# A change to a kernel

A Trainium2 kernel in raw Bass. Each change is traced through the code before it is run; then its result is given, and at the end why.

## The inputs

From the reference program:

~~~python
D_MODEL = 1024
BATCH = 1
SEQ = 128
DEPTH = 1
DEC_BATCH = 1
DEC_SEQ = 512
PAST_LEN = 128
GRID_W = 64
HEAD_DIM = 64
N_Q_HEADS = 8
N_KV_HEADS = 2
GQA_GROUP = N_Q_HEADS // N_KV_HEADS
D_ATTN = N_Q_HEADS * HEAD_DIM
D_KV = N_KV_HEADS * HEAD_DIM
RWKV_HEAD = 64
N_RWKV_HEADS = 8
D_RWKV = N_RWKV_HEADS * RWKV_HEAD
DECAY_LORA = 32
AAA_LORA = 32
GATE_LORA = 96
D_RWKV_IN = 3 * D_RWKV + 2 * DECAY_LORA + 2 * AAA_LORA + GATE_LORA
D_IN = D_ATTN + 2 * D_KV + D_RWKV_IN
D_MIX = D_ATTN + D_RWKV
RWKV_SPLITS = [D_RWKV, 2 * D_RWKV, 3 * D_RWKV, 3 * D_RWKV + 2 * DECAY_LORA, 3 * D_RWKV + 2 * DECAY_LORA + 2 * AAA_LORA]
N_GROUPS = 4
EXPERTS_PER_GROUP = 4
N_EXPERTS = N_GROUPS * EXPERTS_PER_GROUP
TOP_K_FINE = 2
D_EXPERT = 512
Q_BLOCK = 128
ROPE_THETA = 10000.0
NORM_EPS = 1e-6
GN_EPS = 64e-5
DECAY_SCALE = 0.6065306597
kernel_name = 'hymba_gqa_rwkv7_hmoe_diffusion_step'
~~~

The reference program's inputs, by name, type and shape:

~~~text
x_prompt: float32 [1, 128, 1024]
x_sample: float32 [1, 512, 1024]
cache_k: float32 [1, 1, 128, 2, 64]
cache_v: float32 [1, 1, 128, 2, 64]
state_rwkv: float32 [1, 1, 2, 8, 64, 64]
c: float32 [1, 1024]
c_ctx: float32 [1024]
w_mod: float32 [1, 1024, 6144]
b_mod: float32 [1, 6144]
norm1_g: float32 [1, 1024]
norm2_g: float32 [1, 1024]
w_in: float32 [1, 1024, 2528]
mu_shift: float32 [1, 2, 1760]
q_norm_g: float32 [1, 64]
k_norm_g: float32 [1, 64]
w0: float32 [1, 2, 512]
w_lora_up: float32 [1, 2, 32, 512]
a0: float32 [1, 2, 512]
a_lora_up: float32 [1, 2, 32, 512]
g_lora_up: float32 [1, 96, 512]
k_k: float32 [1, 512]
k_a: float32 [1, 512]
r_k: float32 [1, 8, 64]
ln_x_g: float32 [1, 512]
ln_x_b: float32 [1, 512]
w_out: float32 [1, 1024, 1024]
router_c: float32 [1, 1024, 4]
router_c_b: float32 [1, 4]
router_f: float32 [1, 1024, 16]
router_f_b: float32 [1, 16]
exp_gate: float32 [1, 16, 1024, 512]
exp_up: float32 [1, 16, 1024, 512]
exp_down: float32 [1, 16, 512, 1024]
~~~

## The kernel

This version passes the check below. Parts that the changes do not touch are left out, as marked.

~~~python
from contextlib import ExitStack
import numpy as np
import concourse.bass as bass
from concourse import mybir
F32 = mybir.dt.float32
I32 = mybir.dt.int32
ACT = mybir.ActivationFunctionType
ALU = mybir.AluOpType
AX = mybir.AxisListType
P = 128
D = 1024
KT = D // P
T_CTX, T_LAT = 128, 512
T = T_CTX + T_LAT
NTT = T // P
# ... lines 16 to 21 left out
D_RWKV = 512
NC4 = D_RWKV // P
# ... lines 24 to 26 left out
C = 64
NCH = T // C
DS = 0.6065306597
NG, EPG, NE = 4, 4, 16
FE = 512
QROWS = 32
CAPQ = (4, 3, 5, 2, 2, 4, 2, 2, 4, 3, 3, 3, 3, 4, 2, 2)
FIXED = (1, 0)
RANK_OF = (14, 15, 0, 8, 9, 1, 10, 11, 2, 4, 5, 6, 7, 3, 12, 13)
NR = sum(CAPQ) // 4
NOV = 12
SPARE_ROW = NE * T
# ... lines 39 to 43 left out
def _const_cols():
    at = 0
    for name, n in (("ident", P), ("sel", 2 * P), ("istack", C), ("upto", 2 * P), ("blockones", P),
                    ("spare", P), ("eye32", 32), ("eye16", 256),
# ... lines 48 to 56 left out
def const_table():
# ... lines 58 to 79 left out
    put("eye16", np.broadcast_to(np.eye(16).reshape(1, 256), (P, 256)))
# ... lines 81 to 110 left out
        self.eng, self.sem, self.n = eng, sem, 0
# ... lines 112 to 115 left out
def build(nc, x_prompt, x_sample, cache_k, cache_v, state_rwkv, c, c_ctx, w_mod, b_mod, norm1_g, norm2_g, w_in,
# ... lines 117 to 120 left out
    with ctx:
        phase_sems = []
        def sem(name):
            one = nc.alloc_semaphore(name)
            phase_sems.append(one)
            return one
        top = [0]
        arena = ctx.enter_context(nc.sbuf_tensor("arena", [P, 53000], F32))
        ps = ctx.enter_context(nc.psum_tensor("ps", [P, 8, 512], F32))
        def view(at, *shape):
            n = int(np.prod(shape))
            assert at + n <= 53000, (at, n)
            v = arena[:, at:at + n]
            if len(shape) == 1:
                return v
            names = "abcdef"[:len(shape)]
            return v.rearrange("p (%s) -> p %s" % (" ".join(names), " ".join(names)), **dict(zip(names, shape)))
# ... lines 138 to 142 left out
        def cst(name, *shape):
            a, n = _CONST[name]
            v = const[:, a:a + n]
            if len(shape) < 2:
                return v
            names = "abcdef"[:len(shape)]
            return v.rearrange("p (%s) -> p %s" % (" ".join(names), " ".join(names)), **dict(zip(names, shape)))
        ident, istack, ones, blockones = cst("ident"), cst("istack"), cst("ones"), cst("blockones")
        stricttri = cst("stricttri")
        eye32 = cst("eye32")
        mask_s = view(_CONST["bsel"][0], 2, 2, 2 * C)
        rope_c, rope_s = cst("rope_c", 4, HD), cst("rope_s", 4, HD)
        upto = cst("upto", 2, P)
        nsel, bsel, sel = cst("nsel"), cst("bsel", NTT, P), cst("sel", 2, P)
# ... lines 157 to 161 left out
        LORA_AT = top[0]
        lora_w = take(D_RWKV)
        take(D_RWKV)
        lora_a = take(D_RWKV)
        take(D_RWKV)
        glora = take(D_RWKV)
# ... lines 168 to 170 left out
        pc_all = take(2, NC4, NCH)
# ... lines 172 to 179 left out
        over_i = ctx.enter_context(nc.sbuf_tensor("over_i", [P, 1 + 2 * NOV], I32))
# ... lines 181 to 187 left out
        xg_d = nc.dram_tensor("gathered_tokens", (SPARE_ROW + P, D), F32, kind="Internal").ap()
        yg_d = nc.dram_tensor("expert_outputs", ((NR + NOV) * P, D), F32, kind="Internal").ap()
        mod_d = nc.dram_tensor("mod_scratch", (2, 4 * D), F32, kind="Internal").ap()
        MIX_SUMS_END = R + 4 * T + T + PAST + 8 * NC4 * T + 2 * NTT * D_RWKV + 24 * P + T + 120
        at = R
        xs = view(at, NTT, D); at += NTT * D
        shift1 = view(at, 2, D); gain1 = view(at + 2 * D, 2, D); at += 4 * D
        ring = view(at, 3, KT, 512); at += 3 * KT * 512
        hT = view(at, KT, T); at += KT * T
        htmp = view(at, 2, D); at += 2 * D
        raw = view(at, 2, T + 4); at += 2 * (T + 4)
        cond = view(at, 2, 2, KT); at += 4 * KT
        modrow = view(at, 2, 512); at += 1024
# ... lines 201 to 206 stand in the diff
        order1 = [(("mod", 0), 0), (("mod", 1), 1), (("mod", 2), 2), (("mod", 3), 0), (("qkv", 0), 1), (("qkv", 1), 2),
                  (("rw", 3), 0), (("rw", 0), 1), (("mod2", 0), 2), (("mod2", 1), 0), (("rw", 1), 2), (("mod2", 2), 0),
                  (("mod2", 3), 1), (("rw", 2), 0), (("mod2", 4), 1), (("mod2", 5), 2), (("mod2", 6), 1), (("mod2", 7), 2)]
        slots, turn_in_slot, held_by = {}, {}, {}
        for what, slot in order1:
            earlier = [w_ for w_ in slots if slots[w_] == slot]
            slots[what], turn_in_slot[what], held_by[what] = slot, len(earlier) + 1, earlier[-1] if earlier else None
        ORDER_MOD = (2, 3, 0, 1)
        def chunk_of(what):
# ... lines 216 to 242 left out
        g1bc = view(CB + NET * T + 2048, D)
        at = max(at, MIX_SUMS_END)
        mrow2 = view(at, 2, 512); at += 1024
        g2row = view(R + 4608, 512)
        gain_rows = cst("gain_rows")
        lora_in, gate_in = rws[:, 12, :], rws[:, 13, :]
        lw_in = view(CB + NET * T + NCH * NC4 * C, T)
        ksq = view(R + NTT * D + 640, NC4, T)
        rk40 = view(LORA_AT + 3 * D_RWKV, P)
# ... lines 252 to 255 left out
        qn = view(R + NTT * D, NTT, 640)
        sq = qn
        hss, hrs = view(R + NTT * D + 3200, NTT, 10), view(R + NTT * D + 3250, NTT, 10)
        sq_ok, hss_ok, hstd_ok, qn_ok, kc_out, tq_mm, tq_ok = (sem(n) for n in (
            "sq_ok", "hss_ok", "hstd_ok", "qn_ok", "kc_out", "tq_mm", "tq_ok"))
        assert at <= 53000, at
# ... lines 262 to 283 left out
        with nc.Block() as block:
            @block.sync
            def _(sp):
                for n, (what, slot) in enumerate(order1):
# ... lines 288 to 290 left out
                        if kind == "mod":
                            sp.wait_ge(modrow_mm, j + 1)
                        elif kind == "qkv":
                            sp.wait_ge(qkv_mm, 2 * NTT)
                        elif kind == "rw":
                            sp.wait_ge(rw_mm, 2 + 4 * ((j + 1) % 4))
                        else:
                            sp.wait_ge(mod2_mm, j + 1)
                    sp.dma_start(ring[:, slot, :, 0:w], src).then_inc(ld_ring[slot], 16)
# ... lines 300 to 305 stand in the diff
                sp.wait_ge(qn_ok, 1)
                sp.dma_start(new_cache_v[0, 0].rearrange("s h d -> s (h d)"), vv[:, 0, :]).then_inc(st_cv, 16)
                sp.dma_start(new_cache_k[0, 0].rearrange("s h d -> s (h d)"), qn[:, 0, 512:640]).then_inc(kc_out, 16)
                for g in range(2):
                    sp.wait_ge(row_ok, g + 1)
                    for cc in range(2):
                        sp.dma_start(mod_d[cc, 2048 * g:2048 * (g + 1)].rearrange("(j n) -> j n", n=512),
                                     mrow2[4 * cc:4 * cc + 4, g, :]).then_inc(st_row[g], 16)
                sp.wait_ge(st_cv, 16)
                sp.wait_ge(kc_out, 16)
            @block.gpsimd
# ... lines 317 to 322 stand in the diff
                for z in range(2):
                    pool.dma_start(lora_w[64 * z:64 * z + 32, :], w_lora_up[0, z]).then_inc(ld_small, 16)
                    pool.dma_start(lora_w[64 * z + 32:64 * z + 33, :], w0[0, z].unsqueeze(0)).then_inc(ld_small, 16)
                    for g in range(2):
                        pool.dma_start(lora_a[64 * g + 32 * z:64 * g + 32 * z + 32, :], a_lora_up[0, z]).then_inc(ld_small, 16)
                for g in range(2):
                    for cc in range(2):
                        pool.dma_start(brow2[4 * cc:4 * cc + 4, g, :], b_mod[0, 2048 * (1 + g):2048 * (2 + g)].rearrange(
                            "(j n) -> j n", n=512)).then_inc(ld_brow[g], 16)
# ... lines 332 to 429 left out
            def _(dve):
# ... lines 431 to 448 left out
                def scaled(tt):
# ... lines 450 to 452 left out
                    dve.tensor_scalar(ssq[:, one], ssq[:, one], 1.0 / D, EPS, ALU.mult, ALU.add).then_inc(var_ok, 1)
# ... lines 454 to 488 left out
                ch(dve.tensor_reduce(hss.rearrange("p a b -> p (a b)"), sq.rearrange("p a (h d) -> p (a h) d", d=HD), AX.X, ALU.add))
# ... lines 490 to 492 left out
                def turned_heads(tt):
# ... lines 494 to 497 left out
                    ch(dve.tensor_tensor(r1, qk[:, tt, :].rearrange("p (h d) -> p h d", d=HD),
                                         hrs[:, tt, :].unsqueeze(2).to_broadcast([P, 10, HD]), ALU.mult))
                    if tt == 0:
                        for g in range(2):
                            dve.tensor_tensor(q_out[:, g], r1[:, 4 * g:4 * g + 4], gq.unsqueeze(1).to_broadcast([P, 4, HD]), ALU.mult)
                        dve.tensor_tensor(xh[:, 8:10], r1[:, 8:10], gk.unsqueeze(1).to_broadcast([P, 2, HD]), ALU.mult).then_inc(qn_ok, 1)
                        dve.wait_ge(qn_ok, 1)
                        return
                    dve.tensor_tensor(xh[:, 0:8], r1[:, 0:8], gq.unsqueeze(1).to_broadcast([P, 8, HD]), ALU.mult)
                    ch(dve.tensor_tensor(xh[:, 8:10], r1[:, 8:10], gk.unsqueeze(1).to_broadcast([P, 2, HD]), ALU.mult))
                    cosb = rope_c[:, tt - 1, :].unsqueeze(1).to_broadcast([P, 10, HD])
# ... lines 509 to 512 left out
                    for k in range(4):
                        ins = dve.tensor_tensor(o4[:, :, k, :], x4[:, :, k ^ 1, :],
                                                s4[:, k, :].unsqueeze(1).to_broadcast([P, 10, 16]), ALU.mult)
# ... lines 516 to 557 left out
            def _(pe):
# ... lines 559 to 638 left out
                for n, e in enumerate(E_ORDER):
# ... lines 640 to 656 left out
                        reduce_rows(ROW_AT[n])
                    for J in MOD2_AT.get(n, ()):
                        mod2(J)
        CHM = R + 4 * T + T + PAST
        chm = view(CHM, 2, NCH, NC4, 4, C)
        at = CHM + 8 * NC4 * T
        sigT = view(at, 2, NTT, D_RWKV)
        prob_c, probT_c = view(at, 2, 4, P), view(at + 8 * P, 2, 4, P); at += 2 * NTT * D_RWKV
        probT = view(at, 2, 2, 6, P); at += 2 * 2 * 6 * P
# ... lines 666 to 673 stand in the diff
        A_, R_, B_, K_ = range(4)
        def side_of(z, j):
# ... lines 676 to 682 stand in the diff
             "wl_mm", "sigw_ok", "al_mm", "siga_ok", "kf_ok", "cs_mm", "exps_ok", "bk_ok", "a_ok", "ops_done", "st_bo"))
        (xs_mm, cmax_ok, cexp_ok, cnorm_ok, ct_mm, ct_ok, cpv_mm, s_mm, max_ok, exp_ok, inv_ok, pt_mm, pt_ok, pv_mm, ev_ok, at_ok,
         dve2) = (sem(n) for n in (
             "ctx_s_mm", "ctx_max_ok", "ctx_exp_ok", "ctx_norm_ok", "ctx_turn_mm", "ctx_turn_ok", "ctx_pv_mm", "s_mm", "max_ok",
             "exp_ok", "inv_ok", "pt_mm", "pt_ok", "pv_mm", "ev_ok", "at_ok", "dve2"))
        st_aT = [sem("st_attn0"), sem("st_attn1")]
        NLAT = NTT - 1
        PAIRS2 = [(L, j) for L in range(NLAT) for j in range(4)]
        NP2 = len(PAIRS2)
# ... lines 692 to 703 left out
        def divisors_with(i, g):
            return NP2 - 1 if (i, g) == (NP2 - 1, 1) else i - 1 if g == 0 else -1
        def divisors(i):
            return probT[:, (i + 1) % 2, 0, 5] if i + 1 < NP2 else probT[:, i % 2, 1, 5]
# ... lines 708 to 714 left out
        STEPS = NCH
        NHEAD = 2 * NC4
        def chunk_at(z, s):
            f, n = (0, N_CTX) if s < N_CTX else (N_CTX, NCH - N_CTX)
# ... lines 719 to 724 left out
        def diagonal(v):
            return v.rearrange("p (b x) -> p b x", b=2)[:, :, 0:512].rearrange("p b (i j) -> p b i j", i=16)[:, :, :, 0:16]
# ... lines 727 to 741 left out
        def solve(dve, ch, lo, hi):
            O = diagonal(Of)
            for i in range(lo, hi):
                pr = prod[:, :, 0:i, 0:i]
                column = Msf.rearrange("p (b x) -> p b x", b=2)[:, :, i:32 * i:32]
                ch(dve.tensor_tensor(pr, column.unsqueeze(2).to_broadcast([P, 2, i, i]),
                                     O[:, :, 0:i, 0:i].rearrange("p b j c -> p b c j"), ALU.mult))
                ch(dve.tensor_reduce(O[:, :, i, 0:i], pr, AX.X, ALU.add))
        MX0, MS0, OF0, PROD0 = (CB + n for n in (0, 1024, 2080, 3136))
        SOLVE_END = CB + 3648
        assert SOLVE_END <= CB + 8 * T
        Mx, Msf, Of, prod = view(MX0, 32, 32), view(MS0, 2 * 528), view(OF0, 2 * 528), view(PROD0, 2, 16, 16)
        EARLY = 11
        first_mm, first_out, ld_mask = sem("first_diag_mm"), sem("first_diag_ok"), sem("ld_mask")
        ROUND = ((0, 1, 2), (3, 4))
        PV = 6
# ... lines 758 to 775 stand in the diff
            @block.tensor
            def _(pe):
                def decay_logits(tt):
                    if tt == 0:
                        pe.wait_ge(tanh_ok, 3)
                        pe.wait_ge(ones_row, 2)
                    if tt >= 2:
                        pe.wait_ge(sigw_ok, 2 * tt - 2)
                    for z in range(2):
                        r_ = slice(64 * z, 64 * z + 33)
# ... lines 786 to 824 left out
                def running_sums(n, p):
                    c4, z = n // 2, 1 - n % 2
                    if n + p == 0:
                        pe.wait_ge(siga_ok, 2 * NC4)
                    else:
                        pe.wait_ge(exps_ok, 2 * n + p)
                    for i, tt in enumerate(ROUND[p]):
                        mm = pe.matmul(ps[:, 7, i * P:(i + 1) * P], sigT[:, z, tt, c4 * P:(c4 + 1) * P], upto[:, z], start=True, stop=True)
                    mm.then_inc(cs_mm, 1)
# ... lines 834 to 845 left out
                def ctx_scores(g):
                    if g == 0:
                        pe.wait_ge(exps_ok, 4 * NC4)
                    else:
                        pe.wait_ge(cexp_ok, 4)
                    for j in range(4):
                        mm = pe.matmul(ps[:, 7, j * P:(j + 1) * P], group(qT, g)[:, j, 0:P], group(kT, g)[:, 0:P], start=True, stop=True)
                    mm.then_inc(xs_mm, 1)
                def turn(i, g):
# ... lines 855 to 863 left out
                    if k >= 0:
                        pe.wait_ge(inv_ok, k + 1)
                        for y in range(2):
                            mm = pe.matmul(ps[64 * y:64 * y + 64, 5, P:2 * P], rinv[:, 2 * k + y:2 * k + y + 1].to_broadcast([P, HD]), ident,
# ... lines 868 to 887 left out
                    spread_norm(c4)
                decay_logits(4)
                for c4 in range(NC4):
                    rate_logits(c4)
                scores(0)
                running_sums(0, 0)
                running_sums(0, 1)
                for i in range(NP2):
                    turn(i, 0)
# ... lines 897 to 911 stand in the diff
                pe.wait_ge(pt_ok, 2 * NP2)
                for g in range(2):
                    for j in range(4):
                        mm = pe.transpose(ps[:, 4 + g, j * P:(j + 1) * P], prob_c[:, g, j], ident)
                mm.then_inc(ct_mm, 1)
                values(NP2 - 1)
                pe.wait_ge(ct_ok, 1)
                for g in range(2):
                    mm = pe.matmul(ps[64 * g:64 * g + 64, 7, :], vv[:, 0, HD * g:HD * g + HD], probT_c[:, g].rearrange("p j t -> p (j t)"),
# ... lines 921 to 923 left out
            def _(act):
# ... lines 925 to 941 left out
                def exps(n, p):
                    c4, z = n // 2, 1 - n % 2
                    act.wait_ge(cs_mm, 2 * n + p + 1)
                    if n >= 2 and p == 0:
                        act.wait_ge(ops_done, n - 1)
# ... lines 947 to 952 left out
                def ctx_exps(g):
                    act.wait_ge(cmax_ok, g + 1)
                    for j in range(4):
                        m = 32 + 4 * g + j
                        act.activation(prob_c[:, g, j], ps[:, 7, j * P:(j + 1) * P], ACT.Exp, bias=negmax[:, m:m + 1],
                                       accum_out=rsum[:, m:m + 1]).then_inc(cexp_ok, 1)
                def exponent(i, g):
# ... lines 960 to 963 left out
                    act.activation(prob[:, g], score_banks(g), ACT.Exp, bias=negmax[:, n:n + 1],
# ... lines 965 to 970 left out
                    tiles = 6 if divisors_with(i, g) >= 0 else 5
                    act.activation(probT[:, i % 2, g, 0:tiles].rearrange("p y t -> p (y t)"), whole(4, tiles * P), ACT.Copy).then_inc(pt_ok, 1)
                def attn_store(tt, n):
                    act.dma_start(attn_d.rearrange("p (a t) -> p a t", a=4)[:, :, tt * P:(tt + 1) * P], attnT[n % 2]).then_inc(st_aT[n % 2], 16)
                for tt in range(NTT):
                    values_turned(tt)
                for k in range(2 * NTT):
                    decays(k)
                for c4 in range(NC4):
# ... lines 980 to 985 stand in the diff
                act.wait_ge(bo_ok, NC4)
                act.dma_start(bonus_d, rws[:, 8:12, :].rearrange("p a t -> p (a t)")).then_inc(st_bo, 16)
                for i in range(NP2):
                    turned(i, 0)
                    if 1 <= i < NP2 - 1:
                        exps((i + 1) // 2, (i + 1) % 2)
                    if i + 1 < NP2:
                        exponent(i + 1, 0)
                    turned(i, 1)
                    if i + 1 < NP2:
                        exponent(i + 1, 1)
                    if i in (0, 2, 4):
                        key_factors(1 + i // 2)
# ... lines 999 to 1009 stand in the diff
                attn_store(NLAT, NLAT - 1)
                act.wait_ge(cpv_mm, 1)
                act.wait_ge(st_aT[0], 32)
                act.activation(attnT[0], ps[:, 7, :].rearrange("p (j t) -> p j t", t=P), ACT.Copy).then_inc(at_ok, 1)
                act.wait_ge(at_ok, 1)
                attn_store(0, NLAT)
                act.wait_ge(st_bo, 16)
                act.wait_ge(st_aT[0], 48)
                act.wait_ge(st_aT[1], 32)
            @block.vector
            def _(dve):
# ... lines 1021 to 1034 left out
                def product(n, k):
# ... lines 1036 to 1044 left out
                    elif k == 2:
                        dve.wait_ge(exps_ok, 2 * n + 2)
                        dve.wait_ge(bk_ok, 2 * n + 1)
                        if n:
                            dve.wait_ge(ops_done, n)
# ... lines 1050 to 1054 left out
                            dve.tensor_tensor(a3[:, :, 1:C], k3[:, :, 1:C], e3[:, :, 0:C - 1], ALU.mult).then_inc(a_ok, 1)
                    elif k == 3:
                        dve.tensor_tensor(B__, B__, ei, ALU.mult)
                    elif k == 4:
                        dve.wait_ge(bk_ok, 2 * n + 2)
                        dve.tensor_tensor(K__, K__, ei, ALU.mult)
                    else:
                        dve.wait_ge(a_ok, n + 1)
                        dve.tensor_tensor(R__, R__, by_chunk(rws[:, c4, :]), ALU.mult).then_inc(ops_done, 1)
                def maximum(i, g):
# ... lines 1065 to 1070 stand in the diff
                def divided(i):
                    L, j = PAIRS2[i]
                    if j == 0 and L >= 2:
                        dve.wait_ge(st_aT[L % 2], 16 * (L // 2))
                    dve.wait_ge(pv_mm, i + 1)
                    dve.wait_ge(pt_ok, min(2 * i + 3, 2 * NP2))
                    dve.tensor_tensor(attnT[L % 2][:, j], ps[:, PV, j * P:(j + 1) * P], divisors(i), ALU.mult).then_inc(ev_ok, 1)
                weighted_keys(0)
                weighted_keys(1)
# ... lines 1080 to 1085 left out
                maximum(0, 0)
                maximum(0, 1)
                for i in range(NP2):
                    product(i // 2, 3 * (i % 2))
                    inverted(i)
                    if i >= 2:
                        divided(i - 2)
                    if i + 1 < NP2:
                        maximum(i + 1, 0)
# ... lines 1095 to 1116 stand in the diff
                nc.clear_and_free_semaphores(phase_sems)
        YACC = CHM + 8 * NC4 * T
# ... lines 1119 to 1125 stand in the diff
                if zone[0] + n <= zone[1]:
                    zone[0] += n
                    return view(zone[0] - n, *shape)
            raise AssertionError((n, zones))
        G = [place_tile(2, 2 * NC4, 2 * C) for _ in range(2)]
        KB = [place_tile(2, NC4, P) for _ in range(2)]
        UV = [place_tile(2, NHEAD, C) for _ in range(2)]
        Mxs = [Mx, view(YACC + 3 * NHEAD * C, 32, 32), Mx]
        T1, T2 = [place_tile(32, 32) for _ in range(2)], [place_tile(32, 32) for _ in range(2)]
# ... lines 1135 to 1141 left out
        pcm = place_tile(2, NC4, NCH, 2)
# ... lines 1143 to 1183 left out
        shift2, gate1, gain2 = (view(CHM + n * CHUNK, 2, D) for n in (8, NCH, NCH + 2))
        attnX, bonus2 = view(CHM + (NCH + 4) * CHUNK, NC4, T), view(CHM + (NCH + 7) * CHUNK, NC4, T)
# ... lines 1186 to 1201 left out
        with nc.Block() as block:
            @block.sync
            def _(sp):
                assert steps_until(1, 0, 2) <= 2 and steps_until(0, 0, 4) <= 4
                assert steps_until(1, 7, NCH) <= 6 and steps_until(1, 4, 7) <= 8
                for s in range(2, STEPS):
# ... lines 1208 to 1219 left out
                        elif s in (4, 5):
                            wout_piece(sp, 4 * (s - 4) + 1 + k)
                        else:
                            a4 = k if s in (6, 8) else 3
                            to, src, got = (bonus2, bonus_d, ld_bo) if s < 8 else (attnX, attn_d, ld_at)
                            sp.dma_start(to[:, a4], src[:, a4 * T:(a4 + 1) * T]).then_inc(got, 16)
                    if s == 3:
                        sp.wait_ge(so_ok, 1)
                        for z in range(2):
# ... lines 1229 to 1235 stand in the diff
                    if s >= 2:
                        pool.wait_ge(y_mm, s - 1)
                    u = UV[s % 2]
                    if s:
                        pool.wait_ge(u_zero, 2 * s)
                    for w in range(2):
                        for jh in range(2):
                            c_ = chunk_at(w ^ jh, s)
                            heads = rows(vt, c_ % 2)[:, c_ // 2].rearrange("q p j n -> q (p j) n")
# ... lines 1245 to 1255 left out
            def _(pe):
# ... lines 1257 to 1267 left out
                def inner(s):
# ... lines 1269 to 1272 left out
                    for p in range(2):
                        for j in range(NC4):
                            h = p * NC4 + j
                            for z in range(2):
                                X = (T1 if z == 0 else T2)[g % 2]
                                for b in range(2):
                                    q = at_block(z, b, j)
                                    mm = pe.matmul(ps[q:q + 32, BINNER, h * 32:(h + 1) * 32],
                                                   block32(G[s % 2], z, b, j)[:, z, h, 32 * b:32 * b + 32],
                                                   block32(X, z, b, j)[:, :, p * 16 + e * 4 + j], start=True, stop=True)
# ... lines 1283 to 1472 left out
            def _(dve):
                ch = Chain(dve, dve4)
                def turn_diag(g):
                    dve.wait_ge(m_ok, 2 * g - (0 if len(GROUPS[g]) == 4 else 1))
                    ch(dve.transpose(Msf[:, 0:1024], Mxs[g].rearrange("p c m -> p (c m)")))
                    dve.nop().then_inc(ms_ok, 1)
                def turn_back(g, half):
# ... lines 1480 to 1483 left out
                    flat = Of[:, 0:1024]
# ... lines 1485 to 1488 left out
                def masked(s, z):
                    dve.wait_ge(g_mm[z], s + 1)
                    dve.tensor_tensor(G[s % 2][:, z].rearrange("q (i y) n -> q i (y n)", y=2),
                                      ps[:, 2 * z:2 * z + 2, :].rearrange("q b (x n) -> q (b x) n", x=2),
                                      mask_s[:, z].rearrange("q y n -> q (y n)").unsqueeze(1).to_broadcast([P, NC4, 4 * C]), ALU.mult).then_inc(g_ok[z], 1)
                def z_out(s):
                    dve.wait_ge(w4_mm, s + 1)
                    dve.tensor_tensor(Zc, ps[:, BINNER, 0:256].rearrange("q (h n) -> q h n", n=32),
                                      eye32.unsqueeze(1).to_broadcast([P, NHEAD, 32]), ALU.add).then_inc(z4_ok, 1)
                def by_head(v):
                    return v.rearrange("q j (p n) -> q j p n", p=2)
                solve(dve, ch, EARLY, 13)
                masked(0, 0)
                solve(dve, ch, 13, 15)
                masked(0, 1)
                solve(dve, ch, 15, 16)
# ... lines 1505 to 1515 left out
                for s in range(STEPS):
                    more = s + 1 < STEPS
                    g, at = 1 + s // 4, s % 4
                    if s < 8:
                        if at == 0:
                            turn_diag(g)
                        solve(dve, ch, *((1, 5), (7, 11), (12, 14), (15, 16))[at])
# ... lines 1523 to 1529 left out
                    if s < 8:
                        if at < 3:
                            solve(dve, ch, *((5, 7), (11, 12), (14, 15))[at])
# ... lines 1533 to 1536 left out
                    if more:
                        z_out(s + 1)
                        for z in range(2):
                            S0, S1 = state_in(s)[:, z], state_out(s)[:, z]
                            sn = ps[:, BSN + z, :].rearrange("q (j n) -> q j n", j=NC4)
                            pc_ = pcm[:, z, :, chunk_at(z, s), :].unsqueeze(3).to_broadcast([P, NC4, 2, C])
# ... lines 1543 to 1557 left out
        rwT, yn = view(CB, NC4, T), view(CB + HALF, NCH, NC4, C)
        catT = [attnX, rwT]
        WOUT = CHM
        h2 = [view(P + D, D), view(P, D), view(CB + HALF + 2 * D, D), view(CB + HALF + D, D), view(CB + HALF, D)]
        XS = 53000 - NTT * D
        xs2 = view(XS, NTT, D)
        gate2 = view(XS - 2 * D, 2, D)
        RING, PIECE = XS - 2 * D - 9 * KT * FE, KT * FE
        h2T = view(CB + HALF + 3 * D, 2, 4, P)
        def h2T_of(tt, k4):
            return h2T[:, tt % 2] if k4 else rwT[:, :, tt * P:(tt + 1) * P]
        assert YACC + NCH * NC4 * C <= XS - 2 * D and RING >= CB + HALF
        wg = [view(RING + j * PIECE, KT, FE) for j in (1, 7, 5)]
        wu = [view(RING + j * PIECE, KT, FE) for j in (2, 3, 6)]
        wd = [view(RING + j * PIECE, 4, D) for j in (8, 4, 0)]
        assert CB + HALF + 4 * D <= RING + PIECE and CB + 2 * HALF <= RING + PIECE and RING + 3 * PIECE <= CHM
        assert CHM + 2 * KT * 512 <= RING + 6 * PIECE and CHM + (NCH + 4) * CHUNK + HALF <= RING + 8 * PIECE
# ... lines 1575 to 1586 left out
        xg = [view(P, D), view(CB + D, D)]
        SEGS = [[] for _ in range(NR)]
# ... lines 1589 to 1596 left out
        def load_rows(eng, r):
            for n, c0, q0, nq in SEGS[r]:
                if n < len(FIXED):
                    src = xg_d[FIXED[n] * T + QROWS * q0:FIXED[n] * T + QROWS * (q0 + nq), :]
                else:
                    src = xg_d[bass.ds(row_at(eng, n) + QROWS * q0, QROWS * nq), :]
# ... lines 1603 to 1605 left out
        lv = [LORA_AT]
        def small_view(*shape):
            v = view(lv[0], *shape)
            lv[0] += int(np.prod(shape))
            assert lv[0] <= LORA_AT + 4 * D_RWKV
            return v
        gmean, gvar = small_view(NCH * NC4), small_view(NCH * NC4)
# ... lines 1613 to 1624 left out
        plan_f, over_f = small_view(2, NE), small_view(1 + 2 * NOV)
# ... lines 1626 to 1639 left out
        with nc.Block() as block:
            @block.sync
            def _(sp):
# ... lines 1643 to 1646 left out
                for a, i in enumerate((2, 1)):
                    for cc in range(2):
                        sp.dma_start(mod_cols[:, a, cc, :], mod_d[cc, D * i:D * (i + 1)].rearrange("(k p) -> p k", p=P),
                                     allow_slow_non_contiguous=True).then_inc(ld_cols, 16)
                for i, dst, done in ((2, gain2, ld_m2), (1, shift2, ld_m2), (3, gate2, ld_g2b)):
                    for cc in range(2):
                        sp.dma_start(dst[:, cc, :], mod_d[cc, D * i:D * (i + 1)].partition_broadcast(P)).then_inc(done, 16)
# ... lines 1654 to 1663 left out
            def _(pool):
                for b, (t0, t1) in enumerate(BATCHES):
                    pool.wait_ge(slot_ok, b + 1)
                    for tt in range(t0, t1):
                        for r in range(2):
                            pool.indirect_dma_start(
                                out=xg_d, out_offset=bass.IndirectOffsetOnAxis(ap=slot_i[:, r * NTT + tt:r * NTT + tt + 1], axis=0),
# ... lines 1671 to 1838 left out
            def _(dve):
                ch = Chain(dve, dve5)
                def bc(v, n):
                    return v.unsqueeze(2).to_broadcast([P, v.shape[1], n])
                def tile_of(v, tt):
                    return v[:, 2 * tt:2 * tt + 2].rearrange("p a b c -> p (a b) c")
                def centre(tt):
                    ya, gm = tile_of(yacc, tt), gmean[:, 8 * tt:8 * tt + 8]
                    ch(dve.tensor_reduce(gm, ya, AX.X, ALU.add))
                    ch(dve.tensor_scalar(gm, gm, 1.0 / C, None, ALU.mult))
                    dve.tensor_tensor(ya, ya, bc(gm, C), ALU.subtract).then_inc(gm_ok, 1)
                def spread(tt):
                    gv = gvar[:, 8 * tt:8 * tt + 8]
                    dve.wait_ge(gsq_ok, tt + 1)
                    ch(dve.tensor_reduce(gv, tile_of(yn, tt), AX.X, ALU.add))
# ... lines 1854 to 1871 left out
                def routing_weights():
                    dve.wait_ge(ld_cols, 64)
                    for cc in range(2):
                        ins = dve.tensor_tensor(shift_w[:, cc], router, mod_cols[:, 1, cc].unsqueeze(2).to_broadcast([P, KT, NG + NE]), ALU.mult)
                    ins.then_inc(rw_ok, 1)
                    for cc in range(2):
                        ins = dve.tensor_tensor(route_w[:, cc], router, mod_cols[:, 0, cc].unsqueeze(2).to_broadcast([P, KT, NG + NE]), ALU.mult)
                    ins.then_inc(rw_ok, 1)
                def base_row():
                    dve.wait_ge(base_mm, 1)
                    both = ps[:, 1, 160:160 + 2 * KT * (NG + NE)].rearrange("p (c k n) -> p c n k", c=2, k=KT)
                    for cc in range(2):
                        ins = dve.tensor_reduce(base[:, cc], both[:, cc], AX.X, ALU.add)
                    ch(ins)
                    ch(dve.tensor_tensor(base, base, rbias.unsqueeze(1).to_broadcast([P, 2, NG + NE]), ALU.add))
# ... lines 1887 to 1899 left out
                def scale_of(tt):
# ... lines 1901 to 1905 left out
                    dve.tensor_scalar(ssq[:, tt:tt + 1], ssq[:, tt:tt + 1], 1.0 / D, EPS, ALU.mult, ALU.add).then_inc(v2_ok, 1)
# ... lines 1907 to 1915 left out
                def first_max(hot, eq, vals, mx, m2):
                    n = vals.shape[1]
                    ch(dve.tensor_reduce(mx, vals, AX.X, ALU.max))
                    ch(dve.tensor_tensor(eq, vals, bc(mx, 4), ALU.is_equal))
                    ch(dve.tensor_tensor(eq, eq, cst("prio").unsqueeze(1).to_broadcast([P, n, 4]), ALU.mult))
                    ch(dve.tensor_reduce(m2, eq, AX.X, ALU.max))
                    ch(dve.tensor_tensor(hot, eq, bc(m2, 4), ALU.is_equal))
                def choose(b, t0, t1):
# ... lines 1924 to 1933 left out
                    picked = ghot[:, ts].unsqueeze(3).to_broadcast([P, n, NG, EPG])
                    ch(dve.tensor_tensor(prod[:, ts].rearrange("p t (g e) -> p t g e", g=NG), by_group, picked, ALU.mult))
                    ch(dve.tensor_reduce(lsel[:, ts], prod[:, ts].rearrange("p t (g e) -> p t e g", g=NG), AX.X, ALU.add))
# ... lines 1937 to 1940 left out
                    for r, hot in ((0, hot1), (1, hot2)):
                        ins = dve.tensor_tensor(E12[:, r, ts].rearrange("p t (g e) -> p t g e", g=NG),
                                                hot[:, ts].unsqueeze(2).to_broadcast([P, n, NG, EPG]), picked, ALU.mult)
                    ch(ins)
                    dve.tensor_tensor(Msum[:, ts], E12[:, 0, ts], E12[:, 1, ts], ALU.add).then_inc(m_ok, 1)
                def place_rows(b, t0, t1):
# ... lines 1947 to 1952 left out
                    ch(dve.tensor_tensor(prod2[:, :, ts], E12[:, :, ts], posn[:, ts].unsqueeze(1).to_broadcast([P, 2, n, NE]), ALU.mult))
                    ch(dve.tensor_reduce(slot_f[:, :, ts], prod2[:, :, ts], AX.X, ALU.add))
# ... lines 1955 to 1984 left out
                ch(dve.tensor_copy(offs[:, 0], cst("expert_row")))
# ... lines 1986 to 2003 left out
                ch(dve.tensor_tensor(cnt, offs[:, NTT], cst("expert_row"), ALU.subtract))
                ch(dve.scalar_tensor_tensor(key, cnt, 16.0, cst("tie"), ALU.mult, ALU.add))
                ch(dve.tensor_tensor(sq, key.unsqueeze(1).to_broadcast([P, NE, NE]), key.unsqueeze(2).to_broadcast([P, NE, NE]), ALU.is_gt))
                ch(dve.tensor_reduce(rank, sq, AX.X, ALU.add))
                ch(dve.tensor_tensor(sq, rank.unsqueeze(1).to_broadcast([P, NE, NE]),
                                     cst("rank_of").unsqueeze(2).to_broadcast([P, NE, NE]), ALU.is_equal))
                ch(dve.tensor_tensor(sq, sq, cst("tile_iota").unsqueeze(1).to_broadcast([P, NE, NE]), ALU.mult))
                ch(dve.tensor_reduce(plan_f[:, 0], sq, AX.X, ALU.add))
                ch(dve.tensor_scalar(plan_f[:, 1], plan_f[:, 0], float(T), None, ALU.mult))
                dve.tensor_copy(plan_i[:, :], plan_f.rearrange("p a n -> p (a n)")).then_inc(table_ok, 1)
        yo, hid, xgT, sg, hidT = view(CB, D), view(CB + 2 * D, FE), view(P + D, KT, P), view(P + 2 * D, FE), view(LORA_AT + 4 * D_RWKV, 4, P)
        assert CB + 2 * D + FE <= RING and P + 2 * D + FE <= _CONST["prio"][0] and lv[0] <= LORA_AT + 4 * D_RWKV
# ... lines 2016 to 2029 left out
        def n_over(eng):
            return eng.value_load(over_i[0:1, 0:1], min_val=0, max_val=NOV)
        with nc.Block() as block:
            @block.sync
            def _(sp):
# ... lines 2035 to 2054 left out
                with sp.If(more > 0):
# ... lines 2056 to 2059 left out
                    with sp.Fori(0, NOV) as j:
# ... lines 2061 to 2069 left out
            def _(pe):
# ... lines 2071 to 2108 left out
                for r in range(1, NR):
                    gate_up(r)
                    if r + 1 < NR:
# ... lines 2112 to 2114 left out
                down(NR - 1)
                pe.wait_ge(over_ok, 1)
                more = n_over(pe)
                with pe.If(more > 0):
                    for one in (o_gm, o_um, o_ym):
                        pe.nop().then_inc(one, 1)
                    pe.wait_ge(yo_a, NR)
                    pe.wait_ge(yo_v, NR)
                    with pe.Fori(0, NOV) as j:
# ... lines 2124 to 2149 left out
            def _(act):
# ... lines 2151 to 2159 left out
                def y_out(r):
# ... lines 2161 to 2166 left out
                    act.dma_start(yg_d[r * P:(r + 1) * P, :], yo).then_inc(y_st, 16)
# ... lines 2168 to 2173 left out
                for r in range(1, NR):
                    sigmoid(r)
                    if r + 1 < NR:
                        x_out(r + 1)
                    if r + 3 < NR:
# ... lines 2179 to 2181 left out
                y_out(NR - 1)
                act.wait_ge(y_st, 16 * NR)
                act.wait_ge(over_ok, 1)
                more = n_over(act)
                with act.If(more > 0):
                    with act.Fori(0, NOV) as j:
                        with act.If(j < more):
                            row = act.value_load(over_i[0:1, bass.ds(j + 1 + NOV, 1)], min_val=0, max_val=SPARE_ROW)
                            act.dma_start(xg[0], xg_d[bass.ds(row, P), :]).then_inc(o_rows, 16)
# ... lines 2191 to 2200 left out
                            act.dma_start(yg_d[bass.ds(j * P + NR * P, P), :], yo).then_inc(o_st, 16)
# ... lines 2202 to 2204 left out
            def _(dve):
                ch = Chain(dve, dve6)
                def wide(v, n):
                    return v.unsqueeze(1).to_broadcast([P, n, v.shape[1]])
                def tall(v, n):
                    return v.unsqueeze(2).to_broadcast([P, v.shape[1], n])
                def lookup(dst, by_expert):
                    ch(dve.tensor_tensor(prod2.rearrange("p r t e -> p (r t) e"), E12.rearrange("p r t e -> p (r t) e"),
                                         wide(by_expert, 2 * NTT), ALU.mult))
                    ch(dve.tensor_reduce(dst.rearrange("p r t -> p (r t)"), prod2.rearrange("p r t e -> p (r t) e"), AX.X, ALU.add))
                def overflow_table():
                    iota = cst("tile_iota")
                    ch(dve.tensor_tensor(sq, tall(rank, NE), wide(iota, NE), ALU.is_equal))
                    ch(dve.tensor_tensor(sq, sq, wide(cst("cap_rows"), NE), ALU.mult))
                    ch(dve.tensor_reduce(capE, sq, AX.X, ALU.add))
                    ch(dve.tensor_tensor(sq, tall(rank, NE), wide(iota, NE), ALU.is_equal))
                    ch(dve.tensor_tensor(sq, sq, wide(cst("out_row"), NE), ALU.mult))
                    ch(dve.tensor_reduce(outE, sq, AX.X, ALU.add))
# ... lines 2223 to 2228 left out
                    hot = sq[:, 0:NOV, :]
                    ch(dve.tensor_tensor(hot, wide(incl, NOV), tall(iota[:, 0:NOV], NE), ALU.is_gt))
                    return hot
                def overflow_rows(hot):
                    iota = cst("tile_iota")
                    late = sq2[:, 0:NOV, :]
                    ch(dve.tensor_tensor(late, wide(ovpos, NOV), tall(iota[:, 0:NOV], NE), ALU.is_le))
                    ch(dve.tensor_tensor(hot, hot, late, ALU.mult))
                    ch(dve.tensor_tensor(late, hot, wide(iota, NOV), ALU.mult))
                    ch(dve.tensor_reduce(over_f[:, 1:1 + NOV], late, AX.X, ALU.add))
                    ch(dve.scalar_tensor_tensor(ovsum, ovpos, -float(P), capE, ALU.mult, ALU.add))
                    ch(dve.tensor_tensor(ovsum, ovsum, cst("expert_row"), ALU.add))
                    ch(dve.tensor_tensor(late, hot, wide(ovsum, NOV), ALU.mult))
                    ch(dve.tensor_reduce(over_f[:, 1 + NOV:], late, AX.X, ALU.add))
                    ch(dve.scalar_tensor_tensor(over_f[:, 1 + NOV:], iota[:, 0:NOV], float(P), over_f[:, 1 + NOV:], ALU.mult, ALU.add))
                    ch(dve.tensor_scalar(over_f[:, 1 + NOV:], over_f[:, 1 + NOV:], float(SPARE_ROW), None, ALU.min))
                    ch(dve.tensor_copy(over_f[:, 0:1], incl[:, NE - 1:NE]))
                    dve.tensor_copy(over_i[:, :], over_f).then_inc(over_ok, 1)
                def result_rows():
                    ch(dve.tensor_tensor(outE, outE, cst("expert_row"), ALU.subtract))
                    ch(dve.tensor_tensor(capE, capE, cst("expert_row"), ALU.add))
                    ch(dve.scalar_tensor_tensor(ovsum, ovpos, float(P), capE, ALU.mult, ALU.subtract))
                    ch(dve.tensor_scalar(ovsum, ovsum, float(NR * P), None, ALU.add))
# ... lines 2252 to 2260 left out
                def weigh(t0, t1):
                    ts = slice(t0, t1)
                    ch(dve.tensor_reduce(gsum[:, ts], expc[:, ts], AX.X, ALU.add))
# ... lines 2264 to 2280 left out
                for r in range(1, NR):
# ... lines 2282 to 2288 left out
                y_out(NR - 1)
                dve.wait_ge(over_ok, 1)
                more = n_over(dve)
                with dve.If(more > 0):
                    with dve.Fori(0, NOV) as j:
# ... lines 2294 to 2301 left out
        yA, yB = view(CB, NTT, D), view(CB + NTT * D, NTT, D)
        got, y7, st7, dve7 = [sem(f"gathered_{tt}") for tt in range(NTT)], sem("y7"), sem("st7"), sem("dve7")
        first7 = sem("first7")
        with nc.Block() as block:
            @block.gpsimd
            def _(pool):
                for tt in range(NTT):
                    for r, dst in enumerate((yA, yB)):
                        pool.indirect_dma_start(
                            out=dst[:, tt, :], out_offset=None, in_=yg_d,
# ... lines 2312 to 2338 left out
_OUTS = [((1, T_CTX, D), 'float32'), ((1, T_LAT, D), 'float32'), ((1, 1, T_CTX, NKV, HD), 'float32'),
# ... lines 2340 to 2357 left out
~~~

## The check

Each version is built for the chip and then run in the instruction-level simulator with its race detector on. The run must end, and the outputs must be finite and agree with the reference within bounds. A version can fail by a data race, a semaphore race, a deadlock, NaN or inf, wrong values, a read of memory that it has not written, or a refusal by the build. The simulator fills memory that was never written with NaN and refuses most reads of bytes that still belong to an earlier tile. The race detector takes semaphore waits and drains, with what follows from them, as order. Queue order serves between TensorE's matmuls and transposes, except in the row-tile case below; on another engine it does not order a compute instruction's write after an earlier compute instruction's read, whatever the distance. It also counts as data races, when nothing orders them, two engines on one PSUM bank and 32-partition quadrant, reads included; two matmuls from different row tiles of one tiling mode into one bank and quadrant; and two Pool instructions in which different Q7 cores both read or both write the same 16 partitions, the cores being counted from each operand's start partition. A wait on an engine's compute instruction covers its earlier compute instructions. Most reads of SBUF or PSUM bytes last written under another tensor's name are refused, padding included.

## Change 1, to the kernel above

~~~diff
--- before.py
+++ after.py
@@ -201,6 +201,13 @@
         brow2 = view(at, 2, 512); at += 1024
         junk = htmp
         kcache = view(at, P); at += P
+        ztile = view(LORA_AT + D_RWKV, 512)
+        z_set, z_done = sem("ztile_set"), nc.alloc_semaphore("zero_done")
+        ZERO_BEHIND = {6: range(0, 7), 7: (7,), 8: (8,), 9: (9,), 10: (10,)}
+        ZERO_LATE = range(11, NE)
+        def zero_region(sp, e, ztile):
+            sp.dma_start(xg_d[e * T:(e + 1) * T, :].rearrange("(p b) (h n) -> p (b h) n", p=P, n=512),
+                         ztile.unsqueeze(1).to_broadcast([P, 2 * NTT, 512])).then_inc(z_done, 16)
         MOD1, NMOD2, NRW = 4, 8, 4
         E_ORDER = [12, 13] + list(range(12))
         MOD2_AT = {3: (0,), 5: (1,), 7: (2,), 9: (3,), 10: (4,), 11: (5,), 12: (6, 7)}
@@ -300,6 +307,10 @@
                     for tt in TOKENS_AFTER.get(n, ()):
                         src_x = x_prompt[0] if tt == 0 else x_sample[0, (tt - 1) * P:tt * P, :]
                         sp.dma_start(xs[:, tt, :], src_x).then_inc(ld_x[tt], 16)
+                    if n == 6:
+                        sp.wait_ge(z_set, 1)
+                    for e in ZERO_BEHIND.get(n, ()):
+                        zero_region(sp, e, ztile)
                     if n == 5:
                         sp.dma_start(const[:, EARLY_CONST:], consts[:, EARLY_CONST:NCONST]).then_inc(ld_const2, 16)
                 sp.wait_ge(kv_ok, NTT)
@@ -317,6 +328,7 @@
             def _(pool):
                 pool.memset(cond32, 0.0).then_inc(cond_zero, 1)
                 pool.memset(raw, 0.0).then_inc(raw_zero, 1)
+                pool.memset(ztile, 0.0).then_inc(z_set, 1)
                 pool.wait_ge(h_ok, 1)
                 for dst, src in small:
                     pool.dma_start(dst, src, allow_slow_non_contiguous=True).then_inc(ld_small, 16)
@@ -666,8 +678,8 @@
         t_ei = [view(at, T), lw_in]; at += T
         t_rk = [t_ei[0], probT.rearrange("p a g y t -> p (a g y t)")[:, 0:T]]
         negmax, rsum, rinv = view(at, 40), view(at + 40, 40), view(at + 80, 40); at += 120
-        zrow = view(53000 - D, D)
-        assert at <= 53000 - D, at
+        zrow = view(53000 - 512, 512)
+        assert at <= 53000 - 512, at
         vt = view(CB + NET * T, NTT, 2, NC4, C)
         attnT = [view(_CONST["rope_c"][0], 4, P), rws[:, 12, 0:4 * P].rearrange("p (j t) -> p j t", t=P)]
         prob = view(LORA_AT, 2, 640)
@@ -676,7 +688,7 @@
             return z ^ (j % 2)
         def place_of(z, k, j):
             return 5 - k if side_of(z, j) and k >= B_ else k
-        z_set, z_done = sem("zrow_set"), nc.alloc_semaphore("zero_done")
+        z_again = sem("zrow_set")
         (rk_ok, vt_mm, vt_ok, bo_mm, bo_ok, kkb_mm, kk_ok, wl_mm, sigw_ok,
          al_mm, siga_ok, kf_ok, cs_mm, exps_ok, bk_ok, a_ok, ops_done, st_bo) = (sem(n) for n in (
              "rk_ok", "vt_mm", "vt_ok", "bo_mm", "bo_ok", "kkb_mm", "kk_ok",
@@ -758,18 +770,18 @@
         with nc.Block() as block:
             @block.sync
             def _(sp):
-                sp.wait_ge(z_set, 1)
-                for e in range(NE):
-                    sp.dma_start(xg_d[e * T:(e + 1) * T, :].rearrange("(b p) n -> p b n", p=P),
-                                 zrow.unsqueeze(1).to_broadcast([P, NTT, D])).then_inc(z_done, 16)
-                sp.dma_start(xg_d[SPARE_ROW:, :], zrow).then_inc(z_done, 16)
-                sp.dma_start(yg_d[NR * P:, :].rearrange("(b p) n -> p b n", p=P),
-                             zrow.unsqueeze(1).to_broadcast([P, NOV, D])).then_inc(z_done, 16)
+                sp.wait_ge(z_again, 1)
+                for e in ZERO_LATE:
+                    zero_region(sp, e, zrow)
+                sp.dma_start(xg_d[SPARE_ROW:, :].rearrange("p (h n) -> p h n", n=512), zrow.unsqueeze(1).to_broadcast([P, 2, 512])).then_inc(z_done, 16)
+                sp.dma_start(yg_d[NR * P:, :].rearrange("(p b) (h n) -> p (b h) n", p=P, n=512),
+                             zrow.unsqueeze(1).to_broadcast([P, 2 * NOV, 512])).then_inc(z_done, 16)
+                sp.wait_ge(z_done, 16 * (NE + 2))
             @block.gpsimd
             def _(pool):
                 for u in range(2):
                     pool.wait_ge(st_row[u], 32)
-                pool.memset(zrow, 0.0).then_inc(z_set, 1)
+                pool.memset(zrow, 0.0).then_inc(z_again, 1)
                 pool.wait_ge(kkb_mm, NC4)
                 pool.dma_start(mask_s.rearrange("p z a n -> p (z a n)"), consts[:, NCONST:]).then_inc(ld_mask, 16)
                 pool.wait_ge(ld_mask, 16)
@@ -897,15 +909,15 @@
                     if i + 1 < NP2:
                         scores(i + 1)
                     turn(i, 1)
-                    if i < NP2 - 2:
-                        running_sums(1 + i // 2, i % 2)
-                    else:
-                        ctx_scores(i - (NP2 - 2))
                     if i == NP2 - 1:
                         pe.wait_ge(ops_done, 2 * NC4)
                         pe.wait_ge(exp_ok, 2 * NP2)
                         for n in range(4):
                             diag_blocks(pe, n, (n - n % 2, n - n % 2 + 1), n % 2).then_inc(first_mm, 1)
+                    if i < NP2 - 2:
+                        running_sums(1 + i // 2, i % 2)
+                    else:
+                        ctx_scores(i - (NP2 - 2))
                     if i:
                         values(i - 1)
                 pe.wait_ge(cnorm_ok, 1)
@@ -980,6 +992,7 @@
                     rates(c4)
                 exps(0, 0)
                 exps(0, 1)
+                act.wait_ge(z_done, 16 * ZERO_LATE[0])
                 exponent(0, 0)
                 exponent(0, 1)
                 key_factors(0)
@@ -999,11 +1012,12 @@
                     if i in (5, 9, 13):
                         act.wait_ge(ev_ok, i - 1)
                         attn_store(i // 4, i // 4 - 1)
-                    if i >= NP2 - 2:
-                        ctx_exps(i - (NP2 - 2))
+                    if i == NP2 - 2:
+                        ctx_exps(0)
                 for n in range(0, 4, 2):
                     act.wait_ge(first_mm, n + 2)
                     diag_out(act, Mx, slice(n, n + 2), n).then_inc(first_out, 1)
+                ctx_exps(1)
                 act.wait_ge(ct_mm, 1)
                 act.activation(probT_c.rearrange("p g j t -> p g (j t)"), ps[:, 4:6, :], ACT.Copy).then_inc(ct_ok, 1)
                 act.wait_ge(ev_ok, NP2)
@@ -1065,6 +1079,10 @@
                     n = 2 * i + g
                     dve.wait_ge(s_mm, n + 1)
                     dve.tensor_reduce(negmax[:, n:n + 1], score_banks(g), AX.X, ALU.max, negate=True).then_inc(max_ok, 1)
+                def ctx_maximum(g):
+                    dve.wait_ge(xs_mm, g + 1)
+                    dve.tensor_reduce(negmax[:, 32 + 4 * g:36 + 4 * g], ps[:, 7, :].rearrange("p (j t) -> p j t", t=P), AX.X, ALU.max,
+                                      negate=True).then_inc(cmax_ok, 1)
                 def inverted(i):
                     dve.wait_ge(exp_ok, 2 * i + 2)
                     dve.reciprocal(rinv[:, 2 * i:2 * i + 2], rsum[:, 2 * i:2 * i + 2]).then_inc(inv_ok, 1)
@@ -1095,22 +1113,23 @@
                         maximum(i + 1, 1)
                     product(i // 2, 3 * (i % 2) + 1)
                     product(i // 2, 3 * (i % 2) + 2)
-                    if i >= NP2 - 2:
-                        g = i - (NP2 - 2)
-                        m4 = negmax[:, 32 + 4 * g:36 + 4 * g]
-                        dve.wait_ge(xs_mm, g + 1)
-                        dve.tensor_reduce(m4, ps[:, 7, :].rearrange("p (j t) -> p j t", t=P), AX.X, ALU.max, negate=True).then_inc(cmax_ok, 1)
-                divided(NP2 - 2)
+                    if i == NP2 - 2:
+                        ctx_maximum(0)
+                dve.wait_ge(ops_done, 2 * NC4)
+                ch(dve.memset(Of, 0.0))
+                ch(dve.tensor_copy(diagonal(Of), cst("eye16", 16, 16).unsqueeze(1).to_broadcast([P, 2, 16, 16])))
+                ctx_maximum(1)
+                dve.wait_ge(first_out, 2)
+                ch(dve.transpose(Msf[:, 0:1024], Mx.rearrange("p c m -> p (c m)")))
+                solve(dve, ch, 1, 5)
                 dve.wait_ge(cexp_ok, 8)
                 ch(dve.reciprocal(rinv[:, 32:40], rsum[:, 32:40]))
                 dve.tensor_tensor(prob_c.rearrange("p g j t -> p (g j) t"), prob_c.rearrange("p g j t -> p (g j) t"),
                                   rinv[:, 32:40].unsqueeze(2).to_broadcast([P, 8, P]), ALU.mult).then_inc(cnorm_ok, 1)
-                ch(dve.memset(Of, 0.0))
-                ch(dve.tensor_copy(diagonal(Of), cst("eye16", 16, 16).unsqueeze(1).to_broadcast([P, 2, 16, 16])))
+                divided(NP2 - 2)
+                solve(dve, ch, 5, 8)
                 divided(NP2 - 1)
-                dve.wait_ge(first_out, 2)
-                ch(dve.transpose(Msf[:, 0:1024], Mx.rearrange("p c m -> p (c m)")))
-                solve(dve, ch, 1, EARLY)
+                solve(dve, ch, 8, EARLY)
         with nc.Block() as block:
             @block.gpsimd
             def _(pool):
@@ -1119,7 +1138,7 @@
         yacc = view(YACC, NCH, NC4, C)
         ytok = view(YACC, NTT, NHEAD, C)
         zones = [[SOLVE_END, CB + 13 * T], [CB + NET * T + NCH * NC4 * C, R], [R, CHM],
-                 [YACC + NCH * NC4 * C, 53000 - D], [LORA_AT, LORA_AT + 4 * D_RWKV]]
+                 [YACC + NCH * NC4 * C, 53000], [LORA_AT, LORA_AT + 4 * D_RWKV]]
         def place_tile(*shape):
             n = int(np.prod(shape))
             for zone in zones:
@@ -1229,7 +1248,6 @@
                             for p in range(2):
                                 sp.dma_start(new_state[0, 0, z].rearrange("(j p) v k -> p v j k", p=2)[p], rows(stage_out[:, z], p)).then_inc(st_state, 16)
                 sp.wait_ge(st_state, 64)
-                sp.wait_ge(z_done, 16 * (NE + 2))
             @block.gpsimd
             def _(pool):
                 for s in range(STEPS):
~~~

### Trace

**1. Hunks, in order.**
- Phase 1 names: adds `ztile` (512 words at LORA_AT+512), `z_set`, `z_done`, `ZERO_BEHIND`, `ZERO_LATE` and `zero_region`.
- Phase 1 `sp`: waits `z_set` at n=6, then zero DMAs for experts 0..10, each +16 on `z_done`.
- Phase 1 `pool`: memset of `ztile`, +1 on `z_set`.
- `zrow` shrinks to 512 words at 52488; its semaphore becomes `z_again`.
- Phase 2 `sp`: experts 11..15, the spare rows and the overflow rows of `yg_d`, then a wait for 288.
- Phase 2 `pool`: the `zrow` memset now signals `z_again`.
- PE: `diag_blocks` moves ahead of `ctx_scores(1)`.
- ACT: a wait `z_done` ≥ 176 before `exponent(0, 0)`; `ctx_exps(1)` moves after both `diag_out`.
- DVE: `ctx_maximum` is factored out; `Of`, the transpose and the solve are split and reordered around the context softmax.
- A zone end moves from 53000-D to 53000; phase 3 loses its `z_done` wait.

**2. Shapes of the zero DMAs.** `xg_d[e*T:(e+1)*T]` has 640 rows = 128 × 5. With n=512 the destination is [128, 10, 512], and `2 * NTT` = 10 matches. The steps for b (1024) and h (512) combine into one step of 512, so no element is named twice. The overflow part has 12 × 128 rows, giving [128, 24, 512], which equals `2 * NOV`. The spare part is [128, 2, 512]. Only the source repeats. All legal.

**3. Who fills `ztile`?** `pool.memset(ztile, 0.0).then_inc(z_set, 1)` precedes `sp.wait_ge(z_set, 1)`. `order1` has 18 entries, so n=6..10 all occur: 7+1+1+1+1 = 11 DMAs, 176 counts. Words 512..1023 of the LORA area belong to the unnamed `take(D_RWKV)`, between `lora_w` and `lora_a`, so no named tile of phase 1 shares them.

**4. Who overwrites `ztile`?** `prob = view(LORA_AT, 2, 640)` covers words 0..1279. `exponent(0, 0)` writes `prob[:, 0]`, words 0..639, over ztile's first 128; `exponent(0, 1)` covers the rest. The early DMAs read those bytes, and the new line `act.wait_ge(z_done, 16 * ZERO_LATE[0])`, i.e. 176, is meant to close that.

**5. Can anything else meet the 176?** `z_done` also receives the increments of seven phase 2 DMAs: 5 late regions + spare + overflow, 288 in all. Is there an order from early completion to late issue? In phase 1 `sp` ends with waits on `row_ok`, `st_cv` and `kc_out`, none on `z_done`. In phase 2 it waits only `z_again`, set by a memset that follows `st_row` waits of 32. Neither `st_row` nor `st_cv` shows that an earlier DMA has landed: the Trainium skill's DMA page says completion is not FIFO per issuing engine. A block boundary joins the engines, but no printed line makes it wait for DMAs in flight.

**6. Numbers.** Suppose fifteen engines have posted their +1 for all 11 early DMAs (165) and the sixteenth for only ten: 175. One engine's +1 from expert 11's DMA then makes 176. ACT proceeds although one engine still has expert 10's reads of `ztile` to do. The skill's DMA page describes exactly this for two DMAs in flight on one semaphore, and asks for one semaphore per slot in flight. Both groups leave from `sp`, so each engine's own +1s are ordered, but across the 16 engines the sum is not. The wait can be met by different increments. Does timing hide it? The late DMAs are issued at the start of phase 2, while ACT's wait comes after `values_turned`, `decays`, `rates` and two `exps`; the late increments are not held back until that wait.

**7. `z_done` at 288.** `sp.wait_ge(z_done, 16 * (NE + 2))` is the total of 11 + 5 + 2 = 18 DMAs; only all of them together meet it. It stands before the end of phase 2, so the zone reaching 53000 overlays `zrow` only after its reads. Removing the phase 3 wait is covered by it.

**8. PE order.** At i=14 PE runs `ctx_scores(0)` once `exps_ok` is 16; ACT supplies that in `exps(7, 1)` of the same trip. At i=15 PE waits `ops_done` 8 and `exp_ok` 32. DVE gives the eighth `ops_done` in `product(7, 5)` without needing `xs_mm` 2; ACT gave the thirty-second `exp_ok` in trip 14. Then four `first_mm`, then `ctx_scores(1)` on `cexp_ok` 4, which follows `cmax_ok` 1. No cycle.

**9. ACT and DVE tails.** ACT: `first_mm` 2 and 4, `first_out`, then `cmax_ok` 2. DVE: `ops_done`, memset of `Of`, `xs_mm` 2, `cmax_ok` 2, then `first_out` 2, four columns, `cexp_ok` 8, `cnorm_ok`. PE's wait on `cnorm_ok` follows `values(14)`; `divided(14)` needs `pv_mm` 15 and `pt_ok` 31, both available. This closes without a cycle as far as printed; `values` has its waits left out.

**10. Earlier writes to Mx and Of.** These lie at CB..CB+3136. The context scores read `qT` and `kT`; the sizes in `CHM = R + 4 * T + T + PAST` suggest they lie from R on, apart from CB, though their definitions are left out. The operands multiplied from `rws` are finished at `ops_done` 8, which DVE and PE both await. Bank 7 passes from scores 0 to scores 1 by `cexp_ok` 4. The solve ranges 1–5, 5–8, 8–11 are the old 1–11.

**11. Weighing.** The one fault found is the 176 threshold on a semaphore that later, unordered DMAs also raise. It is met at ACT's wait before `exponent(0, 0)`. The overwrite of `ztile` is its consequence, so a semaphore race ranks above a data race. A pass would need the check to treat DMAs of one queue as completing in order. The forecast is that the version is refused for a semaphore race on `z_done`.

Verdict before the run: it fails with a semaphore race (chance of passing: 24 in 100).

### Result

The version passed the check. It also gave the right result on a Trainium2 chip.

## Why change 1 passed

A near version failed with a data race:

~~~text
RaceCondition: Single-core race (core 0)
WRITE(arena) without proper synchronization with prior op READ(arena) that updates zero_done to 256, but this WRITE only waited on zero_done >= 176. The prior op is SDMA packets on HWDGE queue of SP (qSPDynamicHW) engines 0,1,2,3,4,5,6,7,8,9,10,11,12,13,14,15 (#45 on engine 0).
Prior Instruction I-1262 :  SP DMACopy out=[dt.float32@gathered_tokens_set+9830400:[[512, 1280], [1, 1], [1, 512]]] in=[dt.float32@arena_set+3511:[[53000, 128], [0, 10], [1, 512]]] queue=qSPDynamicHW mode=Copy oob_is_err=True cce_op=AluOpType.bypass single_packet=False ant_dge_precooked=False  update:S[zero_done]+=16
[cut]
~~~

From that version to this one (the hunks that bear on the fault; 2 others are left out):

~~~diff
--- before.py
+++ after.py
@@ -206,5 +206,5 @@
         ZERO_BEHIND = {6: range(0, 7), 7: (7,), 8: (8,), 9: (9,), 10: (10,)}
         ZERO_LATE = range(11, NE)
-        def zero_region(sp, e):
+        def zero_region(sp, e, ztile):
             sp.dma_start(xg_d[e * T:(e + 1) * T, :].rearrange("(p b) (h n) -> p (b h) n", p=P, n=512),
                          ztile.unsqueeze(1).to_broadcast([P, 2 * NTT, 512])).then_inc(z_done, 16)
@@ -679,5 +679,6 @@
         t_rk = [t_ei[0], probT.rearrange("p a g y t -> p (a g y t)")[:, 0:T]]
         negmax, rsum, rinv = view(at, 40), view(at + 40, 40), view(at + 80, 40); at += 120
-        assert at <= 53000, at
+        zrow = view(53000 - 512, 512)
+        assert at <= 53000 - 512, at
         vt = view(CB + NET * T, NTT, 2, NC4, C)
         attnT = [view(_CONST["rope_c"][0], 4, P), rws[:, 12, 0:4 * P].rearrange("p (j t) -> p j t", t=P)]
@@ -688,4 +689,5 @@
         def place_of(z, k, j):
             return 5 - k if side_of(z, j) and k >= B_ else k
+        z_again = sem("zrow_set")
         (rk_ok, vt_mm, vt_ok, bo_mm, bo_ok, kkb_mm, kk_ok, wl_mm, sigw_ok,
          al_mm, siga_ok, kf_ok, cs_mm, exps_ok, bk_ok, a_ok, ops_done, st_bo) = (sem(n) for n in (
@@ -769,9 +771,10 @@
             @block.sync
             def _(sp):
+                sp.wait_ge(z_again, 1)
                 for e in ZERO_LATE:
-                    zero_region(sp, e)
-                sp.dma_start(xg_d[SPARE_ROW:, :].rearrange("p (h n) -> p h n", n=512), ztile.unsqueeze(1).to_broadcast([P, 2, 512])).then_inc(z_done, 16)
+                    zero_region(sp, e, zrow)
+                sp.dma_start(xg_d[SPARE_ROW:, :].rearrange("p (h n) -> p h n", n=512), zrow.unsqueeze(1).to_broadcast([P, 2, 512])).then_inc(z_done, 16)
                 sp.dma_start(yg_d[NR * P:, :].rearrange("(p b) (h n) -> p (b h) n", p=P, n=512),
-                             ztile.unsqueeze(1).to_broadcast([P, 2 * NOV, 512])).then_inc(z_done, 16)
+                             zrow.unsqueeze(1).to_broadcast([P, 2 * NOV, 512])).then_inc(z_done, 16)
                 sp.wait_ge(z_done, 16 * (NE + 2))
             @block.gpsimd
@@ -779,4 +782,5 @@
                 for u in range(2):
                     pool.wait_ge(st_row[u], 32)
+                pool.memset(zrow, 0.0).then_inc(z_again, 1)
                 pool.wait_ge(kkb_mm, NC4)
                 pool.dma_start(mask_s.rearrange("p z a n -> p (z a n)"), consts[:, NCONST:]).then_inc(ld_mask, 16)
@@ -989,4 +993,5 @@
                 exps(0, 0)
                 exps(0, 1)
+                act.wait_ge(z_done, 16 * ZERO_LATE[0])
                 exponent(0, 0)
                 exponent(0, 1)
~~~

The riskiest place is the reuse of `ztile` (words 512 to 1023 from `LORA_AT`) by `prob = view(LORA_AT, 2, 640)` in phase 2, while zero DMAs may still read it. The near version shows this. Its five late regions, the spare rows and the overflow rows also read `ztile`. The message names the DMA of expert 15 (offset 9830400 = 15 × 640 × 1024), which brings `zero_done` to 256, against a write that waited only for 176. The write's name is cut; the write is likely one into `prob`.

Here `zero_region(sp, e, zrow)` moves the late reads to words 52488 to 52999, with their own memset and `z_again`. Only the 11 early DMAs read `ztile`, and `act.wait_ge(z_done, 16 * ZERO_LATE[0])` asks for their 11 × 16 = 176.

Late increments cannot fill that count if either store awaited before them runs on all sixteen engines. The late DMAs are issued only after phase 1's `sp.wait_ge(st_cv, 16)` and `sp.wait_ge(kc_out, 16)`. Both stores follow the early DMAs and have 128 partitions, so likely k = 16. The Trainium skill's DMA page says that a semaphore increment lands only after every earlier write of its SDMA engine. Sixteen such increments therefore cover the early DMAs on all sixteen engines.

The trace in hindsight. Step 5 went wrong: "Neither `st_row` nor `st_cv` shows that an earlier DMA has landed". It took the DMA page's "not FIFO per issuing engine" as a blanket rule. The page's case is a later DMA with k = 1, whose count says nothing about the other 15 engines. It does fit the `st_row` stores, whose slowest dimension is 4. `vv[:, 0, :]` and `qn[:, 0, 512:640]` span 128 partitions, so their engine counts had to be worked out before they were dismissed.

Step 6 inherited the error. Its state of 175, with expert 11's DMA already in flight, is unreachable if those stores run with k = 16: `sp` issues expert 11 only after `st_cv` and `kc_out` are full. The page's warning about two DMAs sharing one semaphore concerns DMAs in flight together, and the early and late groups are not.

Step 11 repeats the error in "A pass would need the check to treat DMAs of one queue as completing in order": a full count on a later store that uses all sixteen engines is enough.

Steps 4 and 7 counted rightly. Step 4 had already named the line that waits for the early DMAs. The second fault that step 11 derived, an overwrite of `ztile`, is not in this version.

To carry over. When a partial count is awaited on a DMA semaphore that later DMAs also raise, check whether the issuer first waited on a full-width DMA queued after the counted ones, and that every reader of the reused bytes falls within the count.
